# A change to a kernel

A Trainium2 kernel in Tile for eight cores. Each change is traced through the code before it is run; then its result is given, and at the end why.

## The inputs

From the reference program:

~~~python
D_MODEL = 2048
BATCH = 1
SEQ = 512
DEPTH = 1
HEAD_DIM = 128
N_MIX_HEADS = D_MODEL // HEAD_DIM
FOX_HEADS = N_MIX_HEADS // 2
NSA_HEADS = N_MIX_HEADS - FOX_HEADS
NSA_KV_HEADS = 2
NSA_GROUP = NSA_HEADS // NSA_KV_HEADS
N_BRANCH = 3
D_FF = 4 * D_MODEL
ROPE_THETA = 10000.0
Q_BLOCK = 128
CMP_LEN = 32
CMP_STRIDE = 16
CMP_HIDDEN = 2 * HEAD_DIM
SEL_BLOCK = 64
SEL_TOPK = 16
WINDOW = 512
NORM_EPS = 1e-6
ATTN_SCALE = HEAD_DIM ** -0.5
FOX_W = FOX_HEADS * HEAD_DIM
NSA_W = NSA_HEADS * HEAD_DIM
KV_W = NSA_KV_HEADS * HEAD_DIM
IN_SIZES = (FOX_W, FOX_W, FOX_W, FOX_HEADS, NSA_W, KV_W, KV_W, KV_W, KV_W, KV_W, KV_W, N_BRANCH * NSA_HEADS)
D_IN = 3 * FOX_W + FOX_HEADS + NSA_W + 6 * KV_W + N_BRANCH * NSA_HEADS
kernel_name = 'hybrid_fox_nsa_block'
_drawn_inputs = setup_float32
def setup_float32(seed: int = 0) -> dict:
    key = jax.random.key(0)
    ks = jax.random.split(key, 24)
    L = DEPTH
    f32 = jnp.float32
    def nrm(k, shape, scale):
        return jax.random.normal(k, shape, f32) * scale
    return {
        'x': nrm(ks[0], (BATCH, SEQ, D_MODEL), 1.0),
        'c': nrm(ks[1], (BATCH, D_MODEL), 1.0),
        'w_ada': nrm(ks[2], (L, D_MODEL, 6 * D_MODEL), D_MODEL ** -0.5),
        'b_ada': nrm(ks[3], (L, 6 * D_MODEL), 0.02),
        'norm1_g': 1.0 + nrm(ks[4], (L, D_MODEL), 0.05),
        'w_in': nrm(ks[5], (L, D_MODEL, D_IN), D_MODEL ** -0.5),
        'b_forget': jax.random.uniform(ks[6], (L, FOX_HEADS), f32, 1.0, 4.0),
        'fox_q_norm': 1.0 + nrm(ks[7], (L, HEAD_DIM), 0.05),
        'fox_k_norm': 1.0 + nrm(ks[8], (L, HEAD_DIM), 0.05),
        'nsa_q_norm': 1.0 + nrm(ks[9], (L, HEAD_DIM), 0.05),
        'cmp_k_norm': 1.0 + nrm(ks[10], (L, HEAD_DIM), 0.05),
        'slc_k_norm': 1.0 + nrm(ks[11], (L, HEAD_DIM), 0.05),
        'win_k_norm': 1.0 + nrm(ks[12], (L, HEAD_DIM), 0.05),
        'cmp_pe_k': nrm(ks[13], (L, CMP_LEN, HEAD_DIM), 0.2),
        'cmp_w1_k': nrm(ks[14], (L, CMP_LEN * HEAD_DIM, CMP_HIDDEN), (CMP_LEN * HEAD_DIM) ** -0.5),
        'cmp_w2_k': nrm(ks[15], (L, CMP_HIDDEN, HEAD_DIM), CMP_HIDDEN ** -0.5),
        'cmp_pe_v': nrm(ks[16], (L, CMP_LEN, HEAD_DIM), 0.2),
        'cmp_w1_v': nrm(ks[17], (L, CMP_LEN * HEAD_DIM, CMP_HIDDEN), (CMP_LEN * HEAD_DIM) ** -0.5),
        'cmp_w2_v': nrm(ks[18], (L, CMP_HIDDEN, HEAD_DIM), CMP_HIDDEN ** -0.5),
        'w_out': nrm(ks[19], (L, D_MODEL, D_MODEL), D_MODEL ** -0.5),
        'norm2_g': 1.0 + nrm(ks[20], (L, D_MODEL), 0.05),
        'w_up': nrm(ks[21], (L, D_MODEL, D_FF), D_MODEL ** -0.5),
        'w_down': nrm(ks[22], (L, D_FF, D_MODEL), D_FF ** -0.5),
    }
def setup_float32(seed=0):
    import zlib
    import numpy as np
    out = dict(_drawn_inputs(seed))
    spreads = {}
    factors = {'norm1_g': 4.072,
     'fox_q_norm': 8.0,
     'fox_k_norm': 8.0,
     'nsa_q_norm': 8.0,
     'cmp_k_norm': 8.0,
     'slc_k_norm': 8.0,
     'win_k_norm': 8.0,
     'cmp_pe_k': 8.0,
     'cmp_pe_v': 4.72,
     'norm2_g': 2.743}
    for name, (base, spread) in spreads.items():
        noise = np.random.default_rng([zlib.crc32(name.encode()), seed]).standard_normal(out[name].shape)
        drawn = base * np.exp(spread * noise) if base else spread * noise
        out[name] = jnp.asarray(drawn.astype(out[name].dtype))
    for name, factor in factors.items():
        out[name] = (out[name] * factor).astype(out[name].dtype)
    return out
def setup_inputs():
    return {k: jnp.asarray(v).astype(jnp.bfloat16) for k, v in setup_float32(0).items()}
~~~

## The kernel

This version passes the check below. Parts that the changes do not touch are left out, as marked.

~~~python
import contextlib
import numpy as np
import concourse.tile as tile
from concourse import mybir
import concourse.bass as bass
BF = mybir.dt.bfloat16
F32 = mybir.dt.float32
HF = mybir.dt.float16
A = mybir.AluOpType
AF = mybir.ActivationFunctionType
X = mybir.AxisListType.X
C8 = ("core_a", "core_b", "hbm")
C4 = ("core_b", "hbm")
G8 = [list(range(8))]
EPS = 1e-6
NEG = -1e30
def input_shard_spec():
    return {
        "w_out": (None, None, C8),
        "w_up": (None, None, C8),
        "w_down": (None, None, C8),
        "cmp_w1_k": (None, C4, None),
        "cmp_w1_v": (None, C4, None),
        "cmp_pe_k": (None, C4, None),
        "cmp_pe_v": (None, C4, None),
    }
# ... lines 27 to 49 left out
URGENCY = [
# ... lines 51 to 65 left out
class Plan:
    LAG = {"PE": 0.16, "ACT": 0.16, "DVE": 0.14, "POOL": 0.2, "NET": 0.0, "LOAD": 0.0, "SP": 0.0}
    def __init__(self, rings, urgency=None):
        self.rings, self.ops, self.urgency = rings, [], urgency
    def add(self, eng, cost, fn, *needs, take=(), ends=(), at=0.0):
        engs = eng if isinstance(eng, tuple) else (eng,)
        costs = cost if isinstance(cost, tuple) else (cost,)
        take = [take] if isinstance(take, str) else list(take or ())
        ends = [(len(self.ops), take[0]) if e == "self" else e if isinstance(e, tuple) else (e, self.ops[e]["take"][0]) for e in ends]
        self.ops.append(dict(eng=engs, cost=costs, fn=fn, many=isinstance(eng, tuple), needs=[n for n in needs if n is not None],
                             take=take, ends=ends, at=at))
        return len(self.ops) - 1
    def longest(self):
        rank = [0.0] * len(self.ops)
        for i in reversed(range(len(self.ops))):
            o = self.ops[i]
            rank[i] += min(o["cost"]) + self.LAG[o["eng"][0]]
            for d in o["needs"]:
                rank[d] = max(rank[d], rank[i])
        return rank
# ... lines 86 to 121 left out
def kernel(tc, ins, outs):
    nc = tc.nc
    MM = nc.tensor.matmul
    TR = nc.tensor.transpose
    ACT = nc.scalar.activation
    CP = nc.scalar.copy
    V = nc.vector
    E = mybir.EngineType
# ... lines 130 to 133 left out
    SYNC = mybir.DependencyInfo(mybir.DependencyClass.Sync, mybir.DependencyReason.DATA)
    SOON = mybir.DependencyInfo(mybir.DependencyClass.NoSync, mybir.DependencyReason.DATA)
    def behind(op, after):
        tc.add_manual_dep(op.ins, after.ins.name, SOON, reason="an exchange is not over before this")
        return op
    def gate(dma, after):
        tc.add_manual_dep(dma.ins, after.ins.name, SYNC, reason="keeps the load behind the exchange")
        return dma
    with tc.sbuf_pool(name="sb", bufs=1) as P, \
            tc.sbuf_pool(name="rot", bufs=3) as RT, \
            tc.tile_pool(name="ps", bufs=1, space=bass.MemoryType.PSUM) as PS, \
            contextlib.ExitStack() as stack:
        ALL = {E.PE, E.Activation, E.DVE, E.SP, E.Pool}
        stack.enter_context(tc.manual_schedule(engines=ALL))
        def sb(shape, dt, name, tag=None):
            return P.tile(shape, dt, name=name, tag=tag or name)
        def score(shape=(128, 512), dt=F32):
            return PS.tile(list(shape), dt, name="big", tag="big", bufs=2)
        def held(shape=(128, 512), dt=F32):
            return PS.tile(list(shape), dt, name="held", tag="held", bufs=2)
        turn = [0]
        def big(shape=(128, 512), dt=F32):
            turn[0] += 1
            return (score if turn[0] % 2 else held)(shape, dt)
        def trp(shape=(128, 512), dt=BF):
            return PS.tile(list(shape), dt, name="trp", tag="trp", bufs=2)
        def smp(shape=(128, 512), dt=F32):
            return PS.tile(list(shape), dt, name="smp", tag="smp", bufs=2)
        tick = sb([128, 8], F32, "tick")
        ticks = [0]
        def gather(dst, src, then=None):
            with tc.collective(replica_groups=G8, shared_outs=[dst], sems=1) as cc:
                n = cc.remote_dma_broadcast_einops(dst, src, remote_sem=cc.sems[0], repeat="R p f -> S p R f")
                if then is not None:
                    ticks[0] += 1
                    then(nc.gpsimd.memset(tick[:, ticks[0]:ticks[0] + 1], 0.0))
                cc.wait_inc(cc.sems[0], n, acquire=[dst])
# ... lines 171 to 175 left out
        def ada_tile(name):
            return P.tile([128, 8448], BF, name=name, tag="ada", bufs=2)
        def ada_view(t):
            return t[:, 0:8192].rearrange("p (k f) -> p k f", k=16)
        def load_ada(t, blocks, kk, after=None):
            for i, b in enumerate(blocks):
                d = dma(out=t[:, kk * 8:kk * 8 + 8, i * 256:(i + 1) * 256],
                        in_=w_ada[:, kk * 8:kk * 8 + 8, bass.ds(pid * 256 + b * 2048, 256)])
                if after is not None:
                    gate(d, after)
# ... lines 186 to 216 left out
        def load_wtm(q, i):
            k2, (lo, n, col) = slice(4 * q, 4 * q + 4), wtm_cols[i]
            return dma(out=wtm[:, k2, lo:lo + n], in_=w_in[:, k2, bass.ds(col, n)])
# ... lines 220 to 246 left out
        def mod_cols(w, halves=(0, 1), ps=None, ms=range(4)):
            if ps is None:
                ps = smp([128, 2, 4])
            for kh in halves:
                for m in ms:
                    for k in range(8 * kh, 8 * kh + 8):
                        MM(ps[:, kh, m:m + 1], lhsT=w[:, k, m * 128:(m + 1) * 128], rhs=cT[:, k:k + 1], start=(k % 8 == 0), stop=(k % 8 == 7))
            return ps
        def add_bias(out, ps, m, b):
            V.tensor_tensor(out, ps[:, 0, m:m + 2], bT[:, b, :], A.add)
            return V.tensor_tensor(out, ps[:, 1, m:m + 2], out, A.add)
# ... lines 258 to 261 left out
        def xsum(a, mid=2048):
            ACT(junk[:, 0:mid], xt[:, a, 0:mid], AF.Square, accum_out=ss1[:, a:a + 1])
            if mid < 2048:
                V.tensor_tensor_reduce(junk[:, mid:2048], xt[:, a, mid:2048], xt[:, a, mid:2048], 1.0 / 2048, EPS, A.mult, A.add, ssb[:, a:a + 1])
            ACT(rstd1[:, a:a + 1], ss1[:, a:a + 1], AF.Ln, scale=1.0 / 2048, bias=epst[:] if mid == 2048 else ssb[:, a:a + 1])
            ACT(rstd1[:, a:a + 1], rstd1[:, a:a + 1], AF.Exp, scale=-0.5)
        def xscale(a):
            V.tensor_scalar(xt[:, a, :].bitcast(HF), xt[:, a, :], rstd1[:, a:a + 1], None, A.mult)
        def xtrans(a, bank, on_act=(), groups=range(4), later=False):
            left = []
            for kg in groups:
                pt = bank(dt=HF)
                for kk in range(4):
                    k = 4 * kg + kk
                    TR(pt[:, kk * 128:(kk + 1) * 128], xt[:, a, k * 128:(k + 1) * 128].bitcast(HF), idh[:])
                def drain(kg=kg, pt=pt):
                    (CP if kg in on_act else V.tensor_copy)(
                        hT[:, 4 * kg:4 * kg + 4, a * 128:(a + 1) * 128], pt[:].rearrange("p (k t) -> p k t", k=4))
                left.append(drain) if later else drain()
            return left
        idle = smp()
        def warm(n, to=None):
            for _ in range(n):
                to = idle[:] if to is None else to
                MM(to, lhsT=ident, rhs=tb[:, 0:to.shape[-1]], start=True, stop=True)
        xsum(0)
        cc_ = sb([128, 16], F32, "cc_")
        scT = sb([128, 16], F32, "scT")
        cT = sb([128, 16], HF, "cT")
        pt = trp([128, 128])
        TR(pt[:, 0:16], vca[:], ident[0:16, 0:16])
        V.tensor_copy(cc_[:], pt[:, 0:16])
        ACT(scT[:], cc_[:], AF.Exp, scale=-1.0)
        V.tensor_scalar(scT[:], scT[:], 1.0, None, A.add)
        V.reciprocal(scT[:], scT[:])
        V.tensor_tensor(cT[:], scT[:], cc_[:], A.mult)
        xscale(0)
        xsum(1)
        xscale(1)
        xtrans(0, big)
        warm(2)
        ps = mod_cols(ada1, (0,))
        warm(2)
        xtrans(1, big, (1, 3))
        bT = sb([128, 6, 2], F32, "bT")
        g1T = sb([128, 16], F32, "g1T")
        pt = trp([128, 128])
        TR(pt[:, 0:28], vcb[:], ident[0:28, 0:28])
        V.tensor_copy(bT[:], pt[:, 0:12].rearrange("p (h b) -> p b h", h=2))
        V.tensor_copy(g1T[:], pt[:, 12:28])
        warm(2)
        mod_cols(ada1, (1,), ps)
        warm(7)
        xsum(2, 1536)
        add_bias(pay[:, 0:2], ps, 0, 0)
# ... lines 317 to 320 left out
        xsum(3)
        x2 = xtrans(2, trp, (), (0, 1), True) + xtrans(2, smp, (2, 3), (2, 3), True)
        gate(load_wtm(0, 2), pay_op)
        for q in range(1, 4):
# ... lines 325 to 330 left out
        dma(out=tf[:], in_=tf_d[:, :])
        rope = sb([128, 1024], HF, "rope")
        cosT, sinT = rope[:, 0:512], rope[:, 512:1024]
        dma(out=rope[:], in_=rope_d[:, :])
        w2 = sb([128, 2, 2, 128], BF, "w2")
# ... lines 336 to 345 left out
        a1 = sb([128, 8, 2], F32, "a1")
        V.scalar_tensor_tensor(a1[:], evm[:, :, 2:4], 1.0, g1T[:].rearrange("p (r h) -> p r h", h=2), A.add, A.mult)
        wz = evm[:, :, 4:36].bitcast(BF).rearrange("p r (h c) -> p r h c", h=2)
        def zcols(q):
            to = wtm[:, 4 * q:4 * q + 4, :].rearrange("p (r h) f -> p r h f", h=2)
            V.tensor_copy(to[:, :, :, 320:321], wz[:, 2 * q:2 * q + 2, :, bass.ds(pid, 1)])
            V.tensor_copy(to[:, :, :, 321:324], wz[:, 2 * q:2 * q + 2, :, bass.ds(pid * 3 + 8, 3)])
        def affine(k, lo, hi, on_act=False):
            sc, sh, z = a1[:, k // 2, k % 2:k % 2 + 1], evm[:, k // 2, k % 2:k % 2 + 1], hT[:, k, lo:hi]
            if on_act:
                ACT(z, z, AF.Identity, scale=sc, bias=sh)
            else:
                V.tensor_scalar(z, z, sc, sh, A.mult, A.add)
        ptm = [big([128, 324]) for _ in range(4)]
        def proj(k, a):
            MM(ptm[a][:], lhsT=hT[:, k, a * 128:(a + 1) * 128], rhs=wtm[:, k, :], start=(k == 0), stop=(k == 15))
# ... lines 362 to 372 left out
        for k in range(4, 8):
# ... lines 374 to 377 left out
            if k == 5:
                x3 = xtrans(3, trp, (), (0, 1), True)
        for drain in x3:
            drain()
# ... lines 382 to 392 left out
        for k in range(12, 16):
            affine(k, 0, 512)
        kvs = sb([128, 4, 192], HF, "kvs", tag="kvs")
        fv = sb([128, 4, 128], BF, "fv")
        zz = sb([128, 4, 4], F32, "zz")
        kv_out = []
        for a in range(4):
# ... lines 400 to 403 left out
            if a > 0:
                b = a - 1
                (V.tensor_copy if b % 2 else CP)(fv[:, b, :], ptm[b][:, 192:320])
        kva = sb([128, 8, 768], HF, "kva", tag="K")
        gather(kva[:], kvs[:].rearrange("p a f -> p (a f)"))
        V.tensor_copy(fv[:, 3, :], ptm[3][:, 192:320])
# ... lines 410 to 416 left out
        qg = sb([128, 2], F32, "qg")
        sq_d = float(128 ** -0.5)
        class Head:
            def __init__(self, name, ps, gain):
                self.ps, self.gain = ps, gain
                self.o = sb([128, 512], HF, name)
            def square(self):
                self.sq = RT.tile([128, 512], BF, name="sq", bufs=3)
                ACT(self.sq[:], self.ps[:], AF.Square)
            def total(self):
                self.pn = smp()
                MM(self.pn[:], lhsT=ones[:], rhs=self.sq[:], start=True, stop=True)
            def root(self):
                self.rs = RT.tile([128, 512], F32, name="rs", bufs=2)
                ACT(self.rs[:], self.pn[:], AF.Ln, scale=1.0 / 128, bias=epst[:])
                ACT(self.rs[:], self.rs[:], AF.Exp, scale=-0.5)
            def scaled(self):
                V.scalar_tensor_tensor(self.o[:], self.ps[:], self.gain, self.rs[:], A.mult, A.mult)
            def rotate(self):
                self.pr = smp()
                MM(self.pr[:], lhsT=rot, rhs=self.o[:], start=True, stop=True)
            def roped(self, out):
                t1 = RT.tile([128, 512], HF, name="t1", bufs=2)
                t2 = RT.tile([128, 512], HF, name="t2", bufs=2)
                V.tensor_tensor(t2[:], self.o[:], cosT, A.mult)
                V.tensor_tensor(t1[:], self.pr[:], sinT, A.mult)
                V.tensor_tensor(out, t1[:], t2[:], A.add)
        def fm(ps, blk, lo, hi):
            for k in range(lo, hi):
                MM(ps[:], lhsT=wfm[:, k, blk * 128:(blk + 1) * 128], rhs=hT[:, k, :], start=(k == 0), stop=(k == 15))
        pt = trp([128, 128])
        TR(pt[:, 0:24], vcc[:], ident[0:24, 0:24])
        V.tensor_copy(vcT[:], pt[:, 0:24])
        V.tensor_scalar(qg[:, 0:1], vcT[:, 0:1], sq_d, None, A.mult)
        V.tensor_scalar(qg[:, 1:2], vcT[:, 2:3], sq_d, None, A.mult)
        fkg, ckg, skg, wkg, g2T = vcT[:, 1:2], vcT[:, 3:4], vcT[:, 4:5], vcT[:, 5:6], vcT[:, 6:8]
        plan = Plan({"big": 2, "held": 2, "trp": 2, "smp": 2, "sq": 3, "rs": 2, "pr": 4, "pT": 4}, URGENCY)
        op = plan.add
        mm = lambda n: 0.263 * n / 512 + 0.004
        vread = lambda w: 0.065 + w / 960
        act = lambda w: 0.052 + w / 1200
        half16 = lambda w: 0.069 + w / 3840
        zf = sb([128, 4], F32, "zf")
        lf = sb([128, 4], F32, "lf")
        ab = sb([128, 4], F32, "ab")
        gts = sb([128, 4, 3], F32, "gts")
        ncm = sb([128, 4], F32, "ncm")
        negc = sb([65, 512], BF, "negc")
        t = {}
        z1 = op("DVE", .01, lambda: None)
        g1 = op("ACT", .1, lambda: ACT(gts[:], zz[:, :, 1:4], AF.Exp, scale=-1.0), z1)
        g2 = op("DVE", .08, lambda: V.tensor_scalar(gts[:], gts[:], 1.0, None, A.add), g1)
        gates = op("DVE", .15, lambda: V.reciprocal(gts[:], gts[:]), g2)
        f1 = op("DVE", .13, lambda: V.tensor_scalar(zf[:], zz[:, :, 0], bfg[:], None, A.add), z1)
        f2 = op("DVE", .07, lambda: V.tensor_scalar(ab[:], zf[:], -1.0, None, A.mult), f1)
        f3 = op("DVE", .07, lambda: V.tensor_tensor(ab[:], ab[:], zf[:], A.max), f2)
        f4 = op("ACT", .1, lambda: ACT(ab[:], ab[:], AF.Exp, scale=-1.0), f3)
        f5 = op("ACT", .19, lambda: ACT(ab[:], ab[:], AF.Ln, bias=onesf[:, 0:1]), f4)
        f6 = op("DVE", .07, lambda: V.tensor_scalar(zf[:], zf[:], 0.0, None, A.min), f3)
        f7 = op("DVE", .07, lambda: V.tensor_tensor(lf[:], zf[:], ab[:], A.subtract), f5, f6)
        lp = sb([128, 4], F32, "lp")
        def l_sum():
            V.memset(lp[:, 0:1], 0.0)
            V.tensor_copy(lp[:, 1:2], lf[:, 0:1])
            V.tensor_tensor(lp[:, 2:3], lf[:, 0:1], lf[:, 1:2], A.add)
            V.tensor_tensor(lp[:, 3:4], lp[:, 2:3], lf[:, 2:3], A.add)
        def c_mm():
            t["c"] = pc = smp([128, 4])
            MM(pc[:], lhsT=tri, rhs=lf[:], start=True, stop=False)
            MM(pc[:], lhsT=onesf[:], rhs=lp[:], start=False, stop=True)
        l0 = op("DVE", .4, l_sum, f7)
        c0 = op("PE", .5, c_mm, l0, take="smp")
        cl = op("DVE", .07, lambda: V.tensor_scalar(ncm[:], t["c"][:], -1.0, None, A.mult), c0, ends=[c0])
        for i in range(3):
            cl = op("DVE", .07, lambda i=i: V.tensor_copy(c3[:, :, 32 * i], ncm[:]), cl)
            if i < 2:
                cl = op("DVE", .07, lambda i=i: V.tensor_tensor(ncm[:], ncm[:], c3[:, :, 32 * i], A.subtract), cl)
        def r_mm():
            t["r"] = smp([65, 512])
            for a in range(4):
                MM(t["r"][:, a * 128:(a + 1) * 128], lhsT=c3[:, a, :], rhs=ident, start=True, stop=True)
        r0 = op("PE", .28, r_mm, cl, take="smp")
        neg = op("ACT", .48, lambda: CP(negc[:], t["r"][:]), r0, ends=[r0])
        nqr = sb([128, 512], HF, "nqr")
        krs = sb([128, 512], HF, "krs")
        krw = sb([128, 512], HF, "krw")
        def fm_ops(hd, name, blk, gain, after=None, arrive=0.0):
            first = None
            for k in range(0, 16, 2):
                def go(k=k):
                    if k == 0:
                        hd[name] = Head(name, held(), gain)
                    fm(hd[name].ps, blk, k, k + 2)
                after = op("PE", 2 * mm(512), go, after, take="held" if k == 0 else None, at=arrive)
                first = after if first is None else first
            return first, after
        def norm_ops(hd, name, first, last):
            a = op("ACT", .478, lambda: hd[name].square(), last, take="sq")
            b = op("PE", mm(512), lambda: hd[name].total(), a, take="smp", ends=[a])
            c = op("ACT", 1.25, lambda: hd[name].root(), b, ends=[b], take="rs")
            return op("DVE", .663, lambda: hd[name].scaled(), c, ends=[first, c])
        def rope_ops(hd, name, out, done):
            a = op("PE", mm(512), lambda: hd[name].rotate(), done, take="smp")
            b = op("DVE", 1.4, lambda: hd[name].roped(out), a, ends=[a])
            return b
        H = {}
        nq_first, nq_last = fm_ops(H, "nqT", 0, qg[:, 1:2])
        nq_done = norm_ops(H, "nqT", nq_first, nq_last)
        nq_rope = rope_ops(H, "nqT", nqr[:], nq_done)
        fq_first, fq_last = fm_ops(H, "fqT", 1, qg[:, 0:1], nq_last)
        fq_done = norm_ops(H, "fqT", fq_first, fq_last)
        fk_first, fk_last = fm_ops(H, "fkT", 2, fkg, fq_last, 12.5)
        fk_done = norm_ops(H, "fkT", fk_first, fk_last)
        ksr = sb([128, 4, 128], HF, "ksr")
        kwr = sb([128, 4, 128], HF, "kwr")
        kcv = sb([128, 2, 4, 128], HF, "kcv")
        vslc = sb([128, 4, 128], HF, "vslc")
        vwin = sb([128, 4, 128], HF, "vwin")
        slot = lambda j: kva[:, bass.ds(grp * 4 + j, 1), :].rearrange("p o (a f) -> p (o a) f", f=192)
        xb = sb([128, 2, 8, 31], HF, "xb")
        def t4(pt, src):
            for a in range(4):
                TR(pt[:, a * 128:(a + 1) * 128], src[:, a, :], idh[:])
        def shifted(i):
            V.tensor_tensor(xb[:, i], kcT[:, i, bass.ds(jq * 8, 496)].rearrange("p (n b) -> p b n", b=16)[:, 0:8, :],
                            vcT[:, 8 + 8 * i:16 + 8 * i].unsqueeze(2).broadcast_to([128, 8, 31]), A.add)
        def pool_values():
            nc.gpsimd.tensor_copy(vslc[:], slot(3)[:, :, 0:128])
            nc.gpsimd.tensor_copy(vwin[:, :, 0:64], slot(2)[:, :, 128:192])
            nc.gpsimd.tensor_copy(vwin[:, :, 64:128], slot(3)[:, :, 128:192])
        kv = op("NET", 5.4, lambda: None)
        vals_in = op("POOL", 1.5, pool_values, kv)
        xbs = []
        for i in range(2):
            a = op("DVE", .2, lambda i=i: V.tensor_copy(kcv[:, i], slot(i)[:, :, 0:128]), kv)
            def tr(i=i):
                t["kc", i] = trp(dt=HF)
                t4(t["kc", i], kcv[:, i])
            b = op("PE", .28, tr, a, take="trp")
            c = op(("ACT", "DVE"), (.478, .331), lambda e, i=i: (CP if e == "ACT" else V.tensor_copy)(kcT[:, i, 0:512], t["kc", i][:]), b, ends=[b])
            xbs.append(op("DVE", .327, lambda i=i: shifted(i), c))
        a1_ = op("DVE", .2, lambda: V.tensor_copy(ksr[:], slot(2)[:, :, 0:128]), kv)
        a2_ = op("DVE", .14, lambda: V.tensor_copy(kwr[:, :, 0:64], slot(0)[:, :, 128:192]), kv)
        a2_ = op("DVE", .14, lambda: V.tensor_copy(kwr[:, :, 64:128], slot(1)[:, :, 128:192]), a2_)
        def k_ops(name, src, gain, out, dep):
            def tr():
                H[name] = Head(name, trp(dt=HF), gain)
                t4(H[name].ps, src)
            b = op("PE", .28, tr, dep, take="trp")
            return rope_ops(H, name, out, norm_ops(H, name, b, b))
        ks_rope = k_ops("ksT", ksr, skg, krs[:], a1_)
        kw_rope = k_ops("kwT", kwr, wkg, krw[:], a2_)
        hid = sb([128, 124], F32, "hid")
        hida = sb([128, 8, 124], F32, "hida", tag="t4a")
        def h_mm():
            t["h"] = ph = smp([128, 4, 31])
            for i in range(2):
                for h in range(2):
                    for l in range(8):
                        MM(ph[:, 2 * i + h, :], lhsT=w1[:, i, l, h * 128:(h + 1) * 128], rhs=xb[:, i, l, :], start=(l == 0), stop=(l == 7))
        h0 = op("PE", .8, h_mm, *xbs, take="smp", at=9.7)
        def h_out():
            t["hid"] = CP(hid[:], t["h"][:].rearrange("p a n -> p (a n)"))
        h1 = op("ACT", .154, h_out, h0, ends=[h0])
        ada2 = ada_view(ada_tile("ada2"))
        ada3 = ada_view(ada_tile("ada3"))
# ... lines 583 to 585 left out
        def loads_one(o_):
            load_ada(ada2, (2, 4), 0, o_)
            load_ada(ada2, (2, 4), 1)
            dma(out=wo[:], in_=ins["w_out"][0].rearrange("(k p) f -> p k f", p=128))
            load_ada(ada3, (3, 5), 0)
            load_ada(ada3, (3, 5), 1)
            up_load(0, None)
        def up_load(n, o_):
            lo, kk = 256 * (n // 2), 8 * (n % 2)
            d = dma(out=wu[:, kk:kk + 8, lo:lo + 256], in_=wuv[:, kk:kk + 8, lo:lo + 256])
            if o_ is not None:
                gate(d, o_)
        pieces = [(1, 2), (3,), (4, 5), (6, 7)]
        def up_next(o_):
            for n in pieces.pop(0):
                up_load(n, o_)
        h2_ = op("NET", 2.9, lambda: gather(hida[:], hid[:], loads_one), h1)
        ada2_in = op("LOAD", 8.5, lambda: None, h2_)
        wo_in = op("LOAD", 3.2, lambda: None, ada2_in)
        ada3_in = op("LOAD", 6.4, lambda: None, wo_in)
        hs = sb([128, 128], F32, "hs", tag="hs4")[:, 0:124]
        he = sb([128, 124], F32, "he", tag="hid")
        hb = sb([128, 4, 31], HF, "hb")
        a = op("DVE", .585, lambda: V.tensor_reduce(hs, hida[:, bass.ds(grp * 4, 4), :].rearrange("p r n -> p n r"), X, A.add), h2_)
        b = op("ACT", .2, lambda: ACT(he[:], hs, AF.Exp, scale=-1.0), a)
        b = op("DVE", .133, lambda: V.tensor_scalar(he[:], he[:], 1.0, None, A.add), b)
        b = op("DVE", .844, lambda: V.reciprocal(he[:], he[:]), b)
        hb_op = op("DVE", .2, lambda: V.tensor_tensor(hb[:].rearrange("p a n -> p (a n)"), hs, he[:], A.mult), b)
        def k_mm():
            t["k"] = pk = smp([128, 3, 128])
            for h in range(2):
                MM(pk[:, 0, 0:31], lhsT=w2[:, 0, h, :], rhs=hb[:, h, :], start=(h == 0), stop=(h == 1))
            for h in range(2):
                MM(pk[0:31, 1, :], lhsT=hb[:, 2 + h, :], rhs=w2[:, 1, h, :], start=(h == 0), stop=(h == 1))
        csq = sb([128, 31], BF, "csq")
        crs = sb([128, 31], F32, "crs")
        k0 = op("PE", .2, k_mm, hb_op, take="smp")
        k1 = op("ACT", .08, lambda: ACT(csq[:], t["k"][:, 0, 0:31], AF.Square), k0)
        vc_op = op("DVE", .2, lambda: V.tensor_copy(vcm[0:31, :], t["k"][0:31, 1, :]), k0)
        k2 = op("PE", .03, lambda: MM(t["k"][:, 2, 0:31], lhsT=ones[:], rhs=csq[:], start=True, stop=True), k1, vc_op)
        def k_root():
            ACT(crs[:], t["k"][:, 2, 0:31], AF.Ln, scale=1.0 / 128, bias=epst[:])
            ACT(crs[:], crs[:], AF.Exp, scale=-0.5)
        k3 = op("ACT", .45, k_root, k2)
        k4 = op("DVE", .16, lambda: V.scalar_tensor_tensor(kcm[:, 0:31], t["k"][:, 0, 0:31], ckg, crs[:], A.mult, A.mult), k3, ends=[k0])
        sums = sb([128, 16], F32, "sums")
        nmax = sb([128, 16], F32, "nmax")
# ... lines 633 to 642 left out
        def s_mm():
            t["s"] = Sc = smp([128, 4, 32])
            for i in range(4):
                MM(Sc[:, i, :], lhsT=H["nqT"].o[:, i * 128:(i + 1) * 128], rhs=kcm[:], start=True, stop=False)
                MM(Sc[:, i, :], lhsT=ident, rhs=kmask[:, i, :], start=False, stop=True)
        s0 = op("PE", .2, s_mm, k4, nq_done, take="smp")
        s1 = op("DVE", .2, lambda: V.tensor_reduce(nmc, t["s"][:], X, A.max, negate=True), s0)
        s2 = op("DVE", .07, lambda: V.tensor_scalar(nmc, nmc, 1e20, None, A.min), s1)
        s3 = op("DVE", .2, lambda: V.tensor_tensor(sc[:], t["s"][:], bc(nmc), A.add), s2, ends=[s0])
        s4 = op("ACT", .2, lambda: ACT(prc[:], sc[:], AF.Exp), s3)
        s5 = op("DVE", .2, lambda: V.tensor_reduce(smc, prc[:], X, A.add), s4)
        s6 = op("DVE", .07, lambda: V.tensor_scalar(smc, smc, 1e-30, None, A.max), s5)
        s7 = op("DVE", .09, lambda: V.reciprocal(smc, smc), s6)
        s8 = op("DVE", .07, lambda: V.tensor_tensor(smc, smc, gts[:, :, 0], A.mult), s7, gates)
        s9 = op("DVE", .2, lambda: V.tensor_tensor(prc[:], prc[:], bc(smc), A.mult), s8)
        def p_tr():
            t["p"] = trp()
            for i in range(4):
                TR(t["p"][0:32, i * 128:(i + 1) * 128], prc[:, i, :], ident)
        s10 = op("PE", .25, p_tr, s9, take="trp")
        s11 = op("ACT", .478, lambda: CP(pTc[:], t["p"][0:32, :]), s10, ends=[s10])
        done = {}
        sent = {}
        def into(half, pieces):
            for lo, lhsT, rhs in pieces:
                left[half] -= 1
                MM(bank[half][:, lo:lo + 128], lhsT=lhsT, rhs=rhs, start=(half not in opened), stop=(left[half] == 0))
                opened.add(half)
        opened = set()
        left = {0: 3 * 3 + 2, 1: 3 * 7 + 2}
        fox_in = {}
        def task(kind, i):
            W, c, half = (i + 1) * 128, "swf".index(kind) * 4 + i, i // 2
            nm, sm = nmax[:, c:c + 1], sums[:, c:c + 1]
            lo = (0 if kind == "f" else 256) + 128 * (i % 2)
            st = {}
            def scores():
                qT, kT, st["v"] = {"f": (H["fqT"].o if kind == "f" else None, H["fkT"].o if kind == "f" else None, fv),
                                   "s": (nqr, krs, vslc), "w": (nqr, krw, vwin)}[kind]
                st["S"] = S = score((128, 512))
                MM(S[:, 0:W], lhsT=qT[:, i * 128:(i + 1) * 128], rhs=kT[:, 0:W], start=True, stop=False)
                if kind == "f":
                    MM(S[:, 0:W], lhsT=ones[0:65, :], rhs=negc[:, 0:W], start=False, stop=False)
                MM(S[:, i * 128:W], lhsT=ident, rhs=cmask, start=False, stop=True)
            deps = {"f": (fq_done, fk_done, neg), "s": (nq_rope, ks_rope), "w": (nq_rope, kw_rope)}[kind]
            a = op("PE", mm(W) * (2 if kind == "f" else 1) + .07, scores, *deps, take="big")
            b = op("DVE", vread(W), lambda: V.tensor_reduce(nm, st["S"][:, 0:W], X, A.max, negate=True), a)
            def expo():
                st["p"] = RT.tile([128, 512], BF, name="pr", bufs=4)
                ACT(st["p"][:, 0:W], st["S"][:, 0:W], AF.Exp, bias=nm, accum_out=sm)
            d = op("ACT", act(W) + .19, expo, b, ends=[a], take="pr")
            e = op("DVE", .07, lambda: V.tensor_scalar(sm, sm, 1e-30, None, A.max), d)
            f = op("DVE", .08, lambda: V.reciprocal(sm, sm), e)
            def weigh():
                p = st["p"][:, 0:W]
                if kind == "f":
                    V.tensor_scalar(p, p, sm, None, A.mult)
                else:
                    g = {"s": 1, "w": 2}[kind]
                    V.tensor_scalar(p, p, sm, gts[:, i, g:g + 1], A.mult, A.mult)
            g = op("DVE", .13 + W / 2700, weigh, f, gates)
            def turn():
                st["pt"] = trp()
                for kt in range(i + 1):
                    TR(st["pt"][:, kt * 128:(kt + 1) * 128], st["p"][:, kt * 128:(kt + 1) * 128], ident)
            h = op("PE", .067 * (i + 1), turn, g, take="trp", ends=[d])
            def drain(e):
                st["pT"] = RT.tile([128, 512], BF, name="pT", bufs=4)
                (CP if e == "ACT" else V.tensor_copy)(st["pT"][:, 0:W], st["pt"][:, 0:W])
            j = op(("ACT", "DVE"), (act(W), .065 + W / 1900), drain, h, ends=[h], take="pT")
            def values():
                if half not in bank:
                    bank[half] = held()
                into(half, [(lo, st["v"][:, kt, :], st["pT"][:, kt * 128:(kt + 1) * 128]) for kt in range(i + 1)])
            fresh = half not in alloc
            k = op("PE", mm(128) * (i + 1), values, j, vals_in if kind != "f" else None, fk_first if fresh else alloc[half],
                   alloc[0] if fresh and half else None, take="held" if fresh else None, ends=[j])
            if fresh:
                alloc[half] = k
            outs_of[half].append(k)
        def cmp_values(half):
            into(half, [(256 + 128 * (i % 2), vcm[:], pTc[:, i * 128:(i + 1) * 128]) for i in range(2 * half, 2 * half + 2)])
        def send(half):
            a = op("DVE", .33, lambda: V.tensor_copy(oown[:, half, 0:256], bank[half][:, 0:256]), *outs_of[half])
            def second():
                done[half] = CP(oown[:, half, 256:512], bank[half][:, 256:512])
            b = op("ACT", .27, second, *outs_of[half])
            e = op("DVE", .01, lambda: None, a, b, ends=[alloc[half]])
            c = op("NET", 4.0, lambda: gather(oall[:, half], oown[:, half, :], up_next), e)
            return c
        for half in range(2):
            for kind in "swf":
                for i in (2 * half, 2 * half + 1):
                    task(kind, i)
            outs_of[half].append(op("PE", .15, lambda half=half: cmp_values(half), s11, vc_op, alloc[half]))
            sent[half] = send(half)
        xTo = sb([128, 2, 512], F32, "xTo")
        m2 = sb([128, 4], F32, "m2")
        a2 = sb([128, 2], F32, "a2")
        def mod_ops(key, w, dep):
            first = last = None
            for kh in range(2):
                for m in (0, 2):
                    def go(kh=kh, m=m, new=first is None):
                        if new:
                            t[key + "w"] = smp()
                            t[key] = t[key + "w"][:, 0:8].rearrange("p (a b) -> p a b", a=2)
                        warm(1, t[key + "w"][:, 128:512])
                        mod_cols(w, (kh,), t[key], (m, m + 1))
                    last = op("PE", .68, go, dep, last, take="smp" if first is None else None)
                    first = last if first is None else first
            return first, last
        def mod_out():
            add_bias(m2[:, 0:2], t["m"], 0, 2)
            add_bias(m2[:, 2:4], t["m"], 2, 4)
            V.scalar_tensor_tensor(a2[:], m2[:, 2:4], 1.0, g2T, A.add, A.mult)
        a, b = mod_ops("m", ada2, ada2_in)
        mod2 = op("DVE", .8, mod_out, b, ends=[a])
        gate2 = sb([128, 2], F32, "gate2")
        gate2B = sb([128, 256], F32, "gate2B")
        dsg = sb([128, 2, 128], F32, "dsg", tag="ds_")
        def three_out():
            for h in range(2):
                V.tensor_tensor(m3[:, h:h + 1], t["n"][:, 0, h:h + 1], bT[:, 3, h:h + 1], A.add)
                V.tensor_tensor(h2o[:, 0, 258 * h + 256:258 * h + 257], t["n"][:, 1, h:h + 1], m3[:, h:h + 1], A.add)
            add_bias(gate2[:], t["n"], 2, 5)
        def gate_out():
            for h in range(2):
                V.tensor_scalar(dsg[:, h, :], identf, gate2[:, h:h + 1], None, A.mult)
        def gate_row():
            t["g"] = smp([128, 256])
            for h in range(2):
                MM(t["g"][:, h * 128:(h + 1) * 128], lhsT=onesf[:], rhs=dsg[:, h, :], start=True, stop=True)
        m3 = sb([128, 2], F32, "m3")
        a, b = mod_ops("n", ada3, ada3_in)
        mod3 = op("DVE", .8, three_out, b, ends=[a])
        a = op("DVE", .4, gate_out, mod3)
        row_op = a = op("PE", .54, gate_row, a, take="smp")
        op("ACT", .27, lambda: CP(gate2B[:], t["g"][:]), a, ends=[a])
        own = []
        for h in range(2):
            def tr(h=h):
                t["x", h] = trp()
                for a in range(4):
                    TR(t["x", h][:, a * 128:(a + 1) * 128], xc[:, a, h * 128:(h + 1) * 128], ident)
            a = op("PE", .28, tr, take="trp", at=14.0)
            own.append(op("ACT", .478, lambda h=h: CP(xTo[:, h, :], t["x", h][:]), a, ends=[a]))
        x2T = sb([128, 2, 512], F32, "x2T", tag="t4b")
        x2q = sb([128, 2, 512], BF, "x2q", tag="j1")
# ... lines 792 to 795 left out
        def wout(half, prev):
            lo = half * 256
            key = "o", half
            last = prev
            first = None
            for h in range(2):
                for k in range(0, 16, 4):
                    def go(h=h, k=k):
                        if h == 0 and k == 0:
                            t[key] = score([128, 2, 256])
                        for kk in range(k, k + 4):
                            o_ = MM(t[key][:, h, :], lhsT=wo[:, kk, h * 128:(h + 1) * 128], rhs=oall[:, half, kk % 8, 256 * (kk // 8):256 * (kk // 8) + 256],
                               start=(kk == 0), stop=(kk == 15))
                    last = op("PE", 4 * mm(256), go, sent[half], wo_in, last, take="big" if first is None else None)
                    first = last if first is None else first
            def x2(h):
                V.scalar_tensor_tensor(x2T[:, h, lo:lo + 256], t[key][:, h, :], m2[:, h:h + 1], xTo[:, h, lo:lo + 256], A.mult, A.add)
            ab = [op("DVE", .4, lambda h=h: x2(h), last, mod2, *own) for h in range(2)]
            sq = [op("ACT", .31, lambda h=h: ACT(x2q[:, h, lo:lo + 256], x2T[:, h, lo:lo + 256], AF.Square), ab[h]) for h in range(2)]
            hh = [op("DVE", .27, lambda h=h: V.tensor_scalar(h2o[:, half, h * 258:h * 258 + 256], x2T[:, h, lo:lo + 256], a2[:, h:h + 1], None, A.mult),
                     ab[h], ends=[first] if h else []) for h in range(2)]
            def tot():
                t["q", half] = pss = smp([128, 2])
                for a in range(2):
                    for h in range(2):
                        MM(pss[:, a:a + 1], lhsT=x2q[:, h, lo + a * 128:lo + (a + 1) * 128], rhs=ones[:, 0:1], start=(h == 0), stop=(h == 1))
            b = op("PE", .1, tot, *sq, take="smp")
            def fin():
                done["w", half] = V.tensor_copy(h2o[:, half, 516:520].bitcast(F32), t["q", half][:])
            c = op("DVE", .07, fin, b, *hh, mod3 if half == 0 else None, ends=[b])
            for a in (2 * half, 2 * half + 1):
                def flip(a=a):
                    t["f", a] = smp([128, 256])
                    for h in range(2):
                        TR(t["f", a][:, h * 128:(h + 1) * 128], x2T[:, h, a * 128:(a + 1) * 128], identf)
                b = op("PE", .27, flip, *ab, take="smp")
                op("ACT", .27, lambda a=a: CP(x2k[:, a, :], t["f", a][:]), b, ends=[b])
            sent["w", half] = op("NET", 4.2, lambda: gather(h2tf[:, half], h2f[:, half, :], up_next), c)
            return last
        for n in range(14):
            op("PE", .27, lambda: warm(1, smp()[:]), take="smp", ends=["self"], at=18.0 + 1.2 * n)
        w_last = wout(0, None)
        wout(1, w_last)
        wd = sb([128, 64, 256], BF, "wd", tag="E")
        wdv = ins["w_down"][0].rearrange("(k p) f -> p k f", p=128)
        uT = sb([128, 2, 2, 1024], BF, "uT", tag="W")
        swc = sb([128, 8], F32, "swc")
        rv2 = sb([128, 4], F32, "rv2")
        stdB = sb([128, 512], F32, "stdB")
        def stds(half):
            ss2 = sb([128, 2], F32, "ss2")
            V.tensor_reduce(ss2[:], h2t[:, half, :, 516:520].bitcast(F32).rearrange("p r a -> p a r"), X, A.add)
            V.tensor_scalar(ss2[:], ss2[:], 1.0 / 2048, EPS, A.mult, A.add)
            V.reciprocal(rv2[:, 2 * half:2 * half + 2], ss2[:])
            return ss2
        def std_roots(ss2):
            std = sb([128, 2], F32, "std")
            ACT(std[:], ss2[:], AF.Ln)
            ACT(std[:], std[:], AF.Exp, scale=0.5)
            return std
        def std_diag(std):
            ds_ = sb([128, 2, 128], F32, "ds_")
            for a in range(2):
                V.tensor_scalar(ds_[:, a, :], identf, std[:, a:a + 1], None, A.mult)
            return ds_
        def std_rows(ds_):
            pst = smp([128, 256])
            for a in range(2):
                MM(pst[:, a * 128:(a + 1) * 128], lhsT=onesf[:], rhs=ds_[:, a, :], start=True, stop=True)
            return pst
        def std_out(half, pst):
            CP(stdB[:, half * 256:half * 256 + 256], pst[:])
        def up(half, m, pu, ks=range(16)):
            n = 257 if half == 0 else 256
            for k in ks:
                o_ = MM(pu[:], lhsT=wu[:, k, m * 128:(m + 1) * 128], rhs=h2t[:, half, k // 2, (k % 2) * 258:(k % 2) * 258 + n], start=(k == 0), stop=(k == 15))
            return o_
        def up_out(half, m, pu):
            lo = half * 256
            if half == 0:
                V.tensor_copy(swc[:, m:m + 1], pu[:, 256:257])
            tmp = RT.tile([128, 256], F32, name="tmp", bufs=2)
            V.scalar_tensor_tensor(tmp[:], stdB[:, lo:lo + 256], swc[:, m:m + 1], pu[:, 0:256], A.mult, A.add)
            V.scalar_tensor_tensor(uT[:, half, m // 4, (m % 4) * 256:(m % 4) * 256 + 256], tmp[:], 0.0, tmp[:], A.max, A.mult)
        keep = {}
        def later(key, fn, *args):
            def go():
                keep[key] = fn(*[keep[x] if isinstance(x, str) else x for x in args])
            return go
        h2A = sent["w", 0]
        b = op("DVE", .5, later("ss", stds, 0), h2A)
        b = op("ACT", .35, later("st", std_roots, "ss"), b)
        b = op("DVE", .3, later("ds", std_diag, "st"), b, row_op)
        p = op("PE", .54, later("ps", std_rows, "ds"), b, take="smp")
        std_op = op("ACT", .27, later("so", std_out, 0, "ps"), p, ends=[p])
        last = h2A
        for m in range(8):
            first = None
            for ks in (range(0, 8), range(8, 16)):
                def go(m=m, ks=ks):
                    if ks[0] == 0:
                        keep[m] = (score if m % 2 else held)([128, 257])
                    keep["o", m] = up(0, m, keep[m], ks)
                last = op("PE", 1.08, go, h2A, last, sent["w", 1] if m > 5 else None,
                          take=("big" if m % 2 else "held") if first is None else None)
                first = last if first is None else first
            op("DVE", .75, lambda m=m: up_out(0, m, keep[m]), last, std_op, ends=[first])
        plan.run()
        for g in range(2):
            for r in range(8):
                k = 8 * r + 4 * g
                gate(dma(out=wd[:, k:k + 4, :], in_=wdv[:, k:k + 4, :]), keep["o", 2])
        def wide(name, tag):
            return sb([128, 8192], BF, name, tag=tag)[:].rearrange("p (r f) -> p r f", r=8)
        ug = {(0, 0): wide("u00", "K"), (0, 1): ada_tile("u01")[:, 0:8192].rearrange("p (r f) -> p r f", r=8)}
        for g in range(2):
            gather(ug[0, g], uT[:, 0, g, :])
        ds_ = std_diag(std_roots(stds(1)))
        wait = []
        for m in range(8):
            pu = big([128, 256])
            up(1, m, pu)
            wait.append((m, pu))
            if m == 1:
                std_out(1, std_rows(ds_))
# ... lines 921 to 930 left out
        for a in range(4):
            half, lo = a // 2, 128 * (a % 2)
            pd = big([128, 256])
            for g in range(2):
                for r in range(8):
# ... lines 936 to 938 left out
            tmp = RT.tile([128, 256], F32, name="tmp", bufs=2)
            V.scalar_tensor_tensor(tmp[:], pd[:], rv2[:, a:a + 1], gate2B[:], A.mult, A.mult)
            y = RT.tile([128, 256], BF, name="y", bufs=2)
            V.tensor_tensor(y[:], tmp[:], x2k[:, a, :], A.add)
            gather(yall[:, a % 2].rearrange("p (r f) -> p r f", r=8), y[:])
            dma(out=outv[:, a, :], in_=yall[:, a % 2])
~~~

## The check

Each version is built for the chip and then run in the instruction-level simulator with its race detector on. The run must end, and the outputs must be finite and agree with the reference within bounds. A version can fail by a data race, a semaphore race, a deadlock, NaN or inf, wrong values, a read of memory that it has not written, or a refusal by the build. The simulator fills memory that was never written with NaN and refuses most reads of bytes that still belong to an earlier tile. Tile gives a tile its slot at its first write; tiles of one tag take their slots in the order in which the code first writes them, while other ready work may be reordered; a deadlock over slots is found when the kernel is built. The race detector takes semaphore waits and drains, with what follows from them, as order. Queue order serves between TensorE's matmuls and transposes, except in the row-tile case below; on another engine it does not order a compute instruction's write after an earlier compute instruction's read, whatever the distance. It also counts as data races, when nothing orders them, two engines on one PSUM bank and 32-partition quadrant, reads included; two matmuls from different row tiles of one tiling mode into one bank and quadrant; and two Pool instructions in which different Q7 cores both read or both write the same 16 partitions, the cores being counted from each operand's start partition. A wait on an engine's compute instruction covers its earlier compute instructions. Most reads of SBUF or PSUM bytes last written under another tensor's name are refused, padding included.

## Change 1, to the kernel above

~~~diff
--- before.py
+++ after.py
@@ -435,12 +435,14 @@
             def rotate(self):
                 self.pr = smp()
                 MM(self.pr[:], lhsT=rot, rhs=self.o[:], start=True, stop=True)
-            def roped(self, out):
-                t1 = RT.tile([128, 512], HF, name="t1", bufs=2)
-                t2 = RT.tile([128, 512], HF, name="t2", bufs=2)
-                V.tensor_tensor(t2[:], self.o[:], cosT, A.mult)
-                V.tensor_tensor(t1[:], self.pr[:], sinT, A.mult)
-                V.tensor_tensor(out, t1[:], t2[:], A.add)
+            def by_cos(self, e):
+                self.t2 = RT.tile([128, 512], HF, name="t2", bufs=2)
+                e.tensor_tensor(self.t2[:], self.o[:], cosT, A.mult)
+            def by_sin(self):
+                self.t1 = RT.tile([128, 512], HF, name="t1", bufs=2)
+                V.tensor_tensor(self.t1[:], self.pr[:], sinT, A.mult)
+            def roped(self, e, out):
+                e.tensor_tensor(out, self.t1[:], self.t2[:], A.add)
         def fm(ps, blk, lo, hi):
             for k in range(lo, hi):
                 MM(ps[:], lhsT=wfm[:, k, blk * 128:(blk + 1) * 128], rhs=hT[:, k, :], start=(k == 0), stop=(k == 15))
@@ -450,12 +452,15 @@
         V.tensor_scalar(qg[:, 0:1], vcT[:, 0:1], sq_d, None, A.mult)
         V.tensor_scalar(qg[:, 1:2], vcT[:, 2:3], sq_d, None, A.mult)
         fkg, ckg, skg, wkg, g2T = vcT[:, 1:2], vcT[:, 3:4], vcT[:, 4:5], vcT[:, 5:6], vcT[:, 6:8]
-        plan = Plan({"big": 2, "held": 2, "trp": 2, "smp": 2, "sq": 3, "rs": 2, "pr": 4, "pT": 4}, URGENCY)
+        plan = Plan({"big": 2, "held": 2, "trp": 2, "smp": 2, "sq": 3, "rs": 2, "t1": 2, "t2": 2, "pr": 4, "pT": 4})
         op = plan.add
         mm = lambda n: 0.263 * n / 512 + 0.004
         vread = lambda w: 0.065 + w / 960
         act = lambda w: 0.052 + w / 1200
         half16 = lambda w: 0.069 + w / 3840
+        COS = .33
+        on = lambda e: V if e == "DVE" else nc.gpsimd
+        either = lambda dve, pool: (("NET", "DVE"), (.01, 9))
         zf = sb([128, 4], F32, "zf")
         lf = sb([128, 4], F32, "lf")
         ab = sb([128, 4], F32, "ab")
@@ -517,8 +522,9 @@
             return op("DVE", .663, lambda: hd[name].scaled(), c, ends=[first, c])
         def rope_ops(hd, name, out, done):
             a = op("PE", mm(512), lambda: hd[name].rotate(), done, take="smp")
-            b = op("DVE", 1.4, lambda: hd[name].roped(out), a, ends=[a])
-            return b
+            b = op("DVE", .67, lambda: hd[name].by_sin(), a, ends=[a], take="t1")
+            c = op(*either(COS, 1.0), lambda e: hd[name].by_cos(on(e)), done, take="t2")
+            return op(*either(COS, 1.0), lambda e: hd[name].roped(on(e), out), b, c, ends=[b, c])
         H = {}
         nq_first, nq_last = fm_ops(H, "nqT", 0, qg[:, 1:2])
         nq_done = norm_ops(H, "nqT", nq_first, nq_last)
@@ -545,7 +551,7 @@
             nc.gpsimd.tensor_copy(vwin[:, :, 0:64], slot(2)[:, :, 128:192])
             nc.gpsimd.tensor_copy(vwin[:, :, 64:128], slot(3)[:, :, 128:192])
         kv = op("NET", 5.4, lambda: None)
-        vals_in = op("POOL", 1.5, pool_values, kv)
+        vals_in = op("NET", 1.7, pool_values, kv)
         xbs = []
         for i in range(2):
             a = op("DVE", .2, lambda i=i: V.tensor_copy(kcv[:, i], slot(i)[:, :, 0:128]), kv)
@@ -693,14 +699,14 @@
             d = op("ACT", act(W) + .19, expo, b, ends=[a], take="pr")
             e = op("DVE", .07, lambda: V.tensor_scalar(sm, sm, 1e-30, None, A.max), d)
             f = op("DVE", .08, lambda: V.reciprocal(sm, sm), e)
-            def weigh():
+            def weigh(e):
                 p = st["p"][:, 0:W]
                 if kind == "f":
-                    V.tensor_scalar(p, p, sm, None, A.mult)
+                    on(e).tensor_scalar(p, p, sm, None, A.mult)
                 else:
                     g = {"s": 1, "w": 2}[kind]
-                    V.tensor_scalar(p, p, sm, gts[:, i, g:g + 1], A.mult, A.mult)
-            g = op("DVE", .13 + W / 2700, weigh, f, gates)
+                    on(e).tensor_scalar(p, p, sm, gts[:, i, g:g + 1], A.mult, A.mult)
+            g = op(*either(.13 + W / 2700, .1 + W / 1000), weigh, f, gates)
             def turn():
                 st["pt"] = trp()
                 for kt in range(i + 1):
@@ -832,8 +838,6 @@
                 op("ACT", .27, lambda a=a: CP(x2k[:, a, :], t["f", a][:]), b, ends=[b])
             sent["w", half] = op("NET", 4.2, lambda: gather(h2tf[:, half], h2f[:, half, :], up_next), c)
             return last
-        for n in range(14):
-            op("PE", .27, lambda: warm(1, smp()[:]), take="smp", ends=["self"], at=18.0 + 1.2 * n)
         w_last = wout(0, None)
         wout(1, w_last)
         wd = sb([128, 64, 256], BF, "wd", tag="E")
~~~

### Trace

**Step 1. The diff, hunk by hunk.**
- `Head.roped` is split into `by_cos(e)` (writes `self.t2`), `by_sin` (DVE, writes `self.t1` from PSUM `self.pr`), and `roped(e, out)`. Tags "t1" and "t2" keep two slots of [128, 512] HF.
- `Plan(...)` gains rings "t1": 2 and "t2": 2 and loses `URGENCY`. New helpers are `COS`, `on` and `either`.
- `rope_ops` makes three planned ops after `rotate`, where there was one. `take` and `ends` name smp, t1 and t2.
- `vals_in` moves from lane "POOL" to "NET".
- `weigh` takes an engine and works in place on the "pr" tile, with scalars `sm` and `gts`.
- The 14 planned `warm` matmuls on smp go.

**Step 2. Which engine do the new ops run on?** `either = lambda dve, pool: (("NET", "DVE"), (.01, 9))` ignores its arguments. `op(*either(...), fn, ...)` therefore passes a tuple of engines and a tuple of costs, so `add` sets `many=True`. The existing two-engine op `lambda e, i=i: (CP if e == "ACT" else ...)` shows that such a function receives an engine name. `on("NET")` is `nc.gpsimd` and `on("DVE")` is `V`. Both names are in `LAG`. How `run` picks is left out; both choices must therefore be sound.

**Step 3. Are the operands legal on Pool?** The Trainium skill's PSUM page says that GpSimd can touch PSUM neither way.
- `by_cos` reads `self.o`, made by `sb([128, 512], HF, name)`, and `cosT`, a slice of the SBUF tile `rope`. It writes `RT` tile t2, in SBUF.
- `roped` reads t1 and t2 and writes `nqr`, `krs` or `krw`, all `sb` tiles.
- `weigh` touches `st["p"]` from `RT`, `sums` and `gts`, all SBUF.

The one PSUM reader, `self.pr`, stays in `by_sin` with `V.tensor_tensor`. For `ksT` and `kwT` the PSUM tile from `trp` is `self.ps`, read by `square` and `scaled` and not by the moved ops. Shapes are [128, 512], or [128, W] with [128, 1] fp32 scalars, all starting at partition 0. No PSUM operand reaches Pool.

**Step 4. Is every byte written before it is read?** In `rope_ops`, c needs `done`, the `scaled` op, which writes the whole of `self.o`. b needs `rotate`, which also needs `done`. The last op needs b and c, so `self.t1` and `self.t2` exist as Python attributes and hold data before `roped`. In `weigh`, `sm` comes from `f` and `gts` from `gates`, both still listed as needs. `p` was written by `expo` over exactly `0:W`: W is 128 for i=0, 384 for i=2 and 512 for i=3. `turn` reads the same W columns afterwards. This closes on the dependency lists.

**Step 5. Do Python names bind rightly?** In `task`, `e` is also the op index of the `sm` clamp, but `def weigh(e)` has its own parameter, as `drain(e)` has. `f` was already built with the index. The lambdas in `rope_ops` capture function arguments, so `hd`, `name` and `out` are bound per call. `on` and `either` are defined before their first use. No stale binding.

**Step 6. Can t1 and t2 deadlock?** There are three ropes: nqT, ksT and kwT. b takes t1 and ends smp; c takes t2; the last op ends `[b, c]`, which `add` turns into (b, "t1") and (c, "t2"). Suppose both rings are full: two of three ropes hold t1 and two of three hold t2. Some rope must hold both, and its last op needs only those two, so it can be issued and frees both. With one rope's t1 missing, its `rotate` can pin one smp bank, but the freeing rope needs no further smp. Tiles are created inside the functions that first write them, so slot order follows issue order in each tag. No cycle.

**Step 7. Third use of a slot: is the write after read ordered?** The third `by_cos` writes the slot of the first t2, which the first `roped` read. With both on Pool, queue order does not satisfy the race detector for a write after a read. However t2 is an ordinary pool tile, not inside a critical section: Tile builds a release that depends on all accessors of the old tile, and makes the semaphores for RAW, WAR and WAW. The Pool RAW from `by_cos` to `roped` on t2 gets the same dependency. The same holds for t1, written on DVE and read on Pool.

**Step 8. Pool cores.** The skill's GPSIMD page warns that consecutive Pool instructions are no barrier between Q7 cores, core k serving 16k..16k+15. Every new Pool operand starts at partition 0 and spans 128, so each core meets only its own partitions in t2, p, `nqr`, `krs` and `krw`. No two cores share 16 partitions.

**Step 9. Can Pool work queued with the gathers hang?** `gather` issues a broadcast, maybe a `tick` memset, then `wait_inc`. A `weigh` behind `gather(hida...)` is delayed by its wait. A hang would need the gather to depend on that later `weigh`. `h2_` needs h1, h0 and `xbs`, none of which needs a rope or a weigh. `send(half)` needs `outs_of[half]`, whose weighs are its ancestors; a plan that issues an op after its needs places them first. A weigh of half 1 may sit behind gather 0, which does not need it. All eight cores run one program, so every core reaches each send before its wait. `run` is left out, so issue after needs is taken from `needs` as the plan's purpose, not read.

**Step 10. Moving `vals_in`.** `pool_values` is unchanged and still needs `kv`. The code was already on `nc.gpsimd`; only its planning lane differs. `values` still lists `vals_in` for "s" and "w". Reads of `vslc` and `vwin` follow their writes by Tile as well.

**Step 11. Dropping `URGENCY`.** The constructor has `urgency=None`, and `longest()` gives ranks from `min(o["cost"])`, valid for tuples. Does another order break accumulation?
- In `into`, `start` is `half not in opened`. For half 0 the first matmul is the fresh task's, because the others need `alloc[half]`. The count is 3·3+2 = 11: tasks give (1+2)·3 = 9 and cmp gives 2. Half 1 has (3+4)·3+2 = 23, as `3 * 7 + 2`. `stop` falls on the last whichever order is taken.
- `up_next` is called by four sends, and `pieces` has four entries; any order of sends still loads pieces 1 to 7.

Sums are order-free apart from rounding.

**Step 12. Removed warm matmuls.** Each took an smp bank with `ends=["self"]` and wrote data nobody read. No wait or later op names them, and `idle` and `warm` stay for other callers. Only clock warmth is lost.

**Step 13. Weighing.** Values are the same products in the same dtypes: cos product to HF, sum to HF, p scaled in bf16. The riskiest new access is Pool writing t2 and `p` in place between ACT's `expo` and PE's `turn`; it closes on `weigh` needing `f` and `gates`, `turn` needing g, and Tile's tracking of those tiles. What remains is the unseen `run` under the default urgency and compute on lane "NET". The forecast is that the check passes, probably more slowly.

Verdict before the run: it passes the check (chance of passing: 80 in 100).

### Result

The version read memory that it had not written, or went out of bounds.

~~~text
concourse.bass_interp.WorkerFailure: Worker process crashed during simulation: 1 (exit code 1), 2 (exit code 1), 3 (exit code 1), 4 (exit code 1), 5 (exit code 1), 6 (exit code 1), 7 (exit code 1), 8 (exit code 1)
Worker 1 raised RuntimeError: Attempt to read data for sbuf tensor wu_565 (id: 68) accessed memory that's potentially conflicting with
- early_a_108 (line 149, id: 9)
(The other workers' errors are in this exception's `raised`, and on stderr.)
~~~

## Trying a fix

Worker 1 read `wu_565` (id 68) where the bytes still belonged to `early_a_108` (line 149, id 9): that part of `wu` was unwritten. Blocks m=4 and m=5 of `up(0, ...)` read columns 512 to 767, loads 4 and 5, the third entry of `pieces`. `up_next` pops one entry per send. Their need `h2A` is `sent["w", 0]`, whose ancestors include only `sent[0]`: two pops, loads 1 to 3. `sent[1]` is no ancestor, so its pop may come later and Tile sees no write before the read. Dropping `URGENCY` set it off, likely by letting these blocks overtake `sent[1]`; step 11 checked only that all pieces load eventually. One repair is to supply a third pop. Needing `sent[1]` does that and keeps the new ranking; m=6 and m=7 already need `sent["w", 1]`, hence all four pops.

~~~diff
--- before.py
+++ after.py
@@ -901,5 +901,5 @@
                         keep[m] = (score if m % 2 else held)([128, 257])
                     keep["o", m] = up(0, m, keep[m], ks)
-                last = op("PE", 1.08, go, h2A, last, sent["w", 1] if m > 5 else None,
+                last = op("PE", 1.08, go, h2A, last, sent["w", 1] if m > 5 else sent[1] if m > 3 else None,
                           take=("big" if m % 2 else "held") if first is None else None)
                 first = last if first is None else first
~~~

Before m=4 the sends 0, 1 and ("w", 0) have then been issued in any order, so three pops have written loads 1 to 5; load 0 came with `h2_`. `sent[1]` needs no `up` block, so there is no cycle, and m=4 takes its "held" slot only afterwards. By the printed costs `sent[1]` already ranks higher through `wout(1)`, so earlier choices should stand. A second fault in the new order or the Pool work could still be hidden. Chance of passing: 77 in 100.

The patched version passed the check.

The run confirms that the third pop was what the failing version lacked, though not that `URGENCY` had kept the order, which the try gave as likely, `run` being left out. The patch cures the fault for any legal order: only m=4 and m=5 gain a need, and m=0 to 3 may still precede `sent[1]`. No printed place besides this needs mending. The patched version was not run on a chip.

## Why change 1 failed

The deciding rule is from the code: an op's `needs`, directly or through their ancestors, must cover every load its matmul reads that another planned op emits, unless the emission order puts that load first anyway, since Tile orders a read only after writes already emitted. The passing kernel lacked this need too; probably its emission order under `URGENCY` protected it, which rests on left-out lines. A chip would be harmed, since the matmul is emitted before its weights' load and multiplies leftover bytes (not run).

The trace in hindsight. Step 11 stopped short. Its sentence "any order of sends still loads pieces 1 to 7" is true, but it does not show that another order is safe: each load must also precede its reader. The readers, the `up` ops with `h2A, last, sent["w", 1] if m > 5 else None`, were visited by no step, although dropping `URGENCY` can reorder exactly such ops. Setting `pieces` beside that needs list gives two guaranteed pops at m = 4, where three are required. Step 7's trust in Tile cannot help where the write is emitted after the read.

Step 9 is also false in saying that a `weigh` behind `gather(hida...)` "is delayed by its wait". By default `cc.wait_inc` itself executes nothing and holds no engine; later accesses to the acquired buffer wait. Its finding of no hang is not affected by that error. Step 10 says that only the planning lane of `vals_in` differs, but its cost also goes from 1.5 to 1.7; the fault does not turn on that.

To carry over. When a change can alter the order in which an op planner emits its ops, by the priority list, the costs, the lanes or the ops themselves, check each op's needs, with their ancestors, against every buffer it reads, including loads issued as a side effect of another op whose pieces are popped in emission order.
